# A change to a kernel

A Trainium2 kernel in Tile. Each change is traced through the code before it is run; then its result is given, and at the end why.

## The inputs

From the reference program:

~~~python
D_MODEL = 1024
BATCH = 1
SEQ = 1024
DEPTH = 2
CHUNK = 64
Q_BLOCK = 128
A_WIDTH = D_MODEL // 2
CONV_WIDTH = 31
B_WIDTH = D_MODEL // 2
LRU_BLOCKS = 8
LRU_BLOCK_DIM = B_WIDTH // LRU_BLOCKS
LRU_CONV_WIDTH = 4
LRU_C = 8.0
IN_WIDTH = 2 * A_WIDTH + 2 * B_WIDTH
DIFF_HEADS = D_MODEL // 128
DIFF_HEAD_DIM = 64
DIFF_V_DIM = 2 * DIFF_HEAD_DIM
QK_WIDTH = DIFF_HEADS * 2 * DIFF_HEAD_DIM
V_WIDTH = DIFF_HEADS * DIFF_V_DIM
ROPE_THETA = 10000.0
D_FF = ((8 * D_MODEL // 3 + 255) // 256) * 256
LN_EPS = 1e-5
DN_ALPHA = (2 * DEPTH) ** 0.25
DN_BETA = (8 * DEPTH) ** -0.25
N_EVEN = (DEPTH + 1) // 2
N_ODD = DEPTH // 2
NEG_INF = -1e30
DEPTH_2 = 1
N_MLSTM_HEADS = 4
MLSTM_WIDTH = D_MODEL // 2
V_HEAD_DIM = MLSTM_WIDTH // N_MLSTM_HEADS
QK_HEAD_DIM = V_HEAD_DIM // 2
QK_WIDTH_2 = N_MLSTM_HEADS * QK_HEAD_DIM
N_GATES = 4 * N_MLSTM_HEADS
CHUNK_2 = 128
N_FOURIER_GROUPS = 4
FOURIER_WIDTH = D_MODEL - MLSTM_WIDTH
FOURIER_GROUP_DIM = FOURIER_WIDTH // N_FOURIER_GROUPS
def setup_inputs(seed=0):
    out = dict(first_inputs(seed))
    for name, value in second_inputs(seed + 1).items():
        if name != "x":
            out[name + "_2"] = value
    return out
def setup_inputs(seed=0):
    import zlib
    import numpy as np
    out = dict(_drawn_inputs(seed))
    spreads = {}
    factors = {'even_cnorm_b': 3.012, 'even_b_a': 33.071, 'even_b_x': 8.0, 'odd_subln_g': 3.354}
    for name, (base, spread) in spreads.items():
        noise = np.random.default_rng([zlib.crc32(name.encode()), seed]).standard_normal(out[name].shape)
        drawn = base * np.exp(spread * noise) if base else spread * noise
        out[name] = __import__('jax').numpy.asarray(drawn.astype(out[name].dtype))
    for name, factor in factors.items():
        out[name] = (out[name] * factor).astype(out[name].dtype)
    return out
~~~

## The kernel

This version passes the check below. Parts that the changes do not touch are left out, as marked.

~~~python
import math
from contextlib import ExitStack
import numpy as np
import concourse.bass as bass
import concourse.tile as tile
from concourse import mybir
from concourse.masks import make_identity
F32 = mybir.dt.float32
F32R = mybir.dt.float32r
BF16 = mybir.dt.bfloat16
AF = mybir.ActivationFunctionType
ALU = mybir.AluOpType
AX = mybir.AxisListType
P = 128
S = 1024
D = 1024
KT = D // P
NTT = S // P
H512 = 512
EPS = 1e-5
DN_ALPHA = 4.0 ** 0.25
ALPHA2 = 2.0 ** 0.25
LAMBDA_INIT = 0.8 - 0.6 * math.exp(-0.3)
NF1 = 2816 // P
NF2 = 4096 // P
NEG = -1.0e30
LATE = 0
L2 = 2
DV = 1
LEAD = 2
FA, FB, FC = (4, 4, 3, 3, 3, 3, 2, 2), (4, 4, 4, 4, 1, 2, 2, 2), (2, 2, 2, 2, 1, 1, 1, 1)
ND2 = (2,) * 8
# ... lines 33 to 38 stand in the diff
LE, LO = 2, 2
LV, LF, TV, TF = 6, 4, 5, 3
COLS = {}
_n = 0
for _name, _w in (
    ("b_in", 16), ("conv_w", 124), ("conv_b", 4), ("cnorm_g", 4), ("cnorm_b", 4),
    ("lconv_w", 16), ("lconv_b", 4), ("b_a", 4), ("b_x", 4), ("lam", 4),
    ("subln_g", 1), ("b_ff1", 32), ("norm_w", 4), ("lqk", 4),
    ("c", 8), ("b_ada", 16), ("mix_g0", 8), ("mix_b0", 8), ("ffn_g0", 8), ("ffn_b0", 8), ("mix_g1", 8),
    ("mix_b1", 8),
):
    COLS[_name] = _n
    _n += _w
NCOL = _n
ROWS = ["mix_g0", "mix_b0", "ffn_g0", "ffn_b0", "mix_g1", "mix_b1", "ffn_g1", "ffn_b1",
        "ln1_g", "ln1_b", "ln2_g", "ln2_b", "b_ff2", "b_gate"] + [f"ada{m}" for m in range(6)]
def half(h):
    return slice(h * H512, (h + 1) * H512)
def blk(i):
    return slice(i * P, (i + 1) * P)
class Feat:
    def __init__(self, net):
        self.net, self.halves = net, [None, None]
    def __getitem__(self, h):
        if self.halves[h] is None:
            self.halves[h] = self.net.x16("xh"), self.net.x16("xl")
        return self.halves[h]
    def rows(self, k, i):
        hi, lo = self[i // 4]
        return hi[:, k, blk(i % 4)], lo[:, k, blk(i % 4)]
class Net:
    def __init__(self, ctx, tc, A):
        self.tc, self.nc, self.A = tc, tc.nc, A
        self.n = 0
        self.moments, self.sums = {}, {}
# ... lines 74 to 92 left out
    def name(self, s):
        self.n += 1
        return f"{s}_{self.n}"
    def c(self, name, i=0):
        k = COLS[name] + i
        return self.col[:, k:k + 1]
    def u(self, name, shape=(P, D), dt=F32):
        return self.up.tile(list(shape), dt, tag="u", name=self.name(name))
    def x16(self, name, shape=(P, KT, H512), dt=F32R):
        return self.xp.tile(list(shape), dt, tag="x", name=self.name(name))
    def small(self, name, w):
        return self.mp.tile([P, w], F32, tag=f"s{w}", name=self.name(name), bufs=16 if w <= 2 else (6 if w <= 8 else (2 if w > 16 else 1)))
    def tmp(self, name, bufs=3):
        return self.mp.tile([P, H512], F32, tag="t512", name=self.name(name), bufs=bufs)
    def pa(self, name):
        return self.psa.tile([P, H512], F32, tag="a", name=self.name(name))
    def pb(self, name):
        return self.psb.tile([P, D], F32, tag="b", name=self.name(name))
    def split(self, hi, lo, src):
        self.nc.scalar.copy(hi, src)
        self.nc.vector.tensor_sub(lo, src, hi.bitcast(F32))
    def raw(self, src, shape=(P, D)):
# ... lines 115 to 117 left out
    def wpair(self, r, shape=(P, D), pool=False):
# ... lines 119 to 123 left out
        self.split(hi, lo, r)
        return hi, lo
    def weight(self, src, shape=(P, KT, P), pool=False):
        return self.wpair(self.raw(src, shape), shape, pool)
    def mm3(self, out, l, r, first, last):
        mm = self.nc.tensor.matmul
        mm(out, l[0], r[0], start=first, stop=False)
        mm(out, l[0], r[1], start=False, stop=False)
        mm(out, l[1], r[0], start=False, stop=last)
    def feat_steps(self, out, w, x, h):
        for k in range(KT):
            self.mm3(out, (w[0][:, k, :], w[1][:, k, :]),
                     (x[h][0][:, k, :], x[h][1][:, k, :]), k == 0, k == KT - 1)
            if k % 2:
                yield
    def feat(self, out, w, x, h):
        for _ in self.feat_steps(out, w, x, h):
            pass
    def gb(self, g, b):
        t = []
        for n in (g, b):
            r = ROWS.index(n)
            t.append(self.u("gb"))
            self.nc.sync.dma_start(t[-1], self.A["rows"][r:r + 1, :].to_broadcast([P, D]))
        return t
    def rsqrt(self, out, var, scale, eps):
        nc = self.nc
        nc.gpsimd.tensor_scalar(out, var, scale, eps, op0=ALU.mult, op1=ALU.add)
        nc.gpsimd.tensor_tensor(out, out, self.mhalf[:, :out.shape[-1]], op=ALU.pow)
    def stats(self, t, n):
        nc = self.nc
        parts = (n + H512 - 1) // H512
        st = self.mp.tile([P, parts, 6], F32, tag=f"bn{parts}", name=self.name("st"), bufs=6)
        for j in range(parts):
            nc.vector.bn_stats(st[:, j, :], t[:, j * H512:min(n, (j + 1) * H512)])
        mv = self.small("mv", 2)
        nc.vector.bn_aggr(mv, st)
        rs = self.small("rs", 1)
        self.rsqrt(rs, mv[:, 1:2], 1.0, EPS)
        return mv, rs
    def sum_of(self, t):
        a = self.sums[id(t)] = self.small("sum", 1)
        return a
    def ln_stats(self, t):
        a = self.sums.pop(id(t), None)
        if a is None:
            mv, rs = self.stats(t, D)
            self.moments[id(t)] = mv[:, 0:1], rs, 1.0
            return
        nc = self.nc
        nm, sq, rs = self.small("nm", 1), self.small("sq", 1), self.small("rs", 1)
        (nc.vector if NMV else nc.gpsimd).tensor_scalar(nm, a, -1.0 / D, None, op0=ALU.mult)
        junk = self.mp.tile([P, D], BF16, tag="t512", name=self.name("junk"), bufs=3)
        nc.scalar.activation(junk, t, AF.Square, bias=nm, accum_out=sq)
        self.rsqrt(rs, sq, 1.0 / D, EPS)
        self.moments[id(t)] = nm, rs, -1.0
    def ln_apply(self, t, gb=None, eng=None, out=None, acc=False, on_dve=False):
        nc = self.nc
        o = t if out is None else out
        mu, rs, sign = self.moments.pop(id(t))
        if gb is not None and eng is None:
            nc.vector.scalar_tensor_tensor(o, t, mu, gb[0], op0=ALU.subtract if sign > 0 else ALU.add, op1=ALU.mult)
            nc.vector.scalar_tensor_tensor(o, o, rs, gb[1], op0=ALU.mult, op1=ALU.add,
                                           accum_out=self.sum_of(o) if acc else None)
        elif on_dve:
            nc.vector.tensor_scalar(o, t, mu, rs, op0=ALU.subtract if sign > 0 else ALU.add, op1=ALU.mult)
        else:
            nm = self.small("nm", 1)
            nc.gpsimd.tensor_scalar(nm, mu, -sign, rs, op0=ALU.mult, op1=ALU.mult)
            nc.scalar.activation(o, t, AF.Identity, bias=nm, scale=rs)
            if gb is not None:
                eng[0].tensor_mul(o, o, gb[0])
                eng[1].tensor_add(o, o, gb[1])
    def pipe(self, stages, tiles=range(NTT)):
        n = len(tiles)
        for t in range(n + max(lag for lag, _ in stages)):
            for lag, f in stages:
                if 0 <= t - lag < n:
                    f(tiles[t - lag])
    def to_feat(self, t, i, x, g=None, b=None, nd=4, small=False):
        nc = self.nc
        if small:
            ps = [self.pa("tr") for _ in range(2)]
            pk = [ps[k // 4][:, blk(k % 4)] for k in range(KT)]
        else:
            p = self.pb("tr")
            pk = [p[:, blk(k)] for k in range(KT)]
        for k in range(KT):
            nc.tensor.transpose(pk[k], t[:, blk(k)], self.ident)
        if g is not None:
            f = self.u("f", (P, KT, P))
            for k in range(KT):
                if k < nd:
                    nc.vector.tensor_scalar(f[:, k, :], pk[k], g[:, k:k + 1], b[:, k:k + 1],
                                            op0=ALU.mult, op1=ALU.add)
                else:
                    nc.scalar.activation(f[:, k, :], pk[k], AF.Identity, bias=b[:, k:k + 1],
                                         scale=g[:, k:k + 1])
# ... lines 222 to 224 left out
        self.split(hi[:, :, blk(i % 4)], lo[:, :, blk(i % 4)], f)
# ... lines 226 to 228 left out
    def load_w_out(self, src, k0):
        w = self.x16("woh", (P, 4, D)), self.x16("wol", (P, 4, D))
        for k in range(4):
            r = self.raw(src[:, k0 + k, :])
            self.split(w[0][:, k, :], w[1][:, k, :], r)
        return w
    def y_tile(self):
        y = self.u("y", (P, 2, 4, P), F32R)
        return y[:, 0], y[:, 1]
    def rows_half(self, p, y, w, h, first=True):
        for k in range(4):
            self.mm3(p, (y[0][:, k, :], y[1][:, k, :]),
                     (w[0][:, k, half(h)], w[1][:, k, half(h)]), first and k == 0, k == 3)
    def rows_out(self, y, w):
        p = self.pb("yo")
        for h in range(2):
            self.rows_half(p[:, half(h)], y, w, h)
        return p
    def softplus_small(self, out, y, w, z):
# ... lines 248 to 253 left out
        for d in (15, 13, 11, 9, 7, 5, 3):
            nc.vector.scalar_tensor_tensor(out, out, 1.0 / d, w, op0=ALU.add, op1=ALU.mult)
        nc.vector.scalar_tensor_tensor(out, out, 1.0, z, op0=ALU.add, op1=ALU.mult)
        nc.vector.tensor_scalar_mul(out, out, 2.0)
    def mixer_even(self, xr, xn, start):
        nc, A = self.nc, self.A
        x = Feat(self)
        w0 = []
        for h in range(2):
            w0.append(self.weight(A["w_in0"][4 - 4 * h]))
            for k in range(0, KT, 2):
                r = self.raw(A["xT"][h, :, k:k + 2, :], (P, 2, H512))
                self.split(x[h][0][:, k:k + 2, :], x[h][1][:, k:k + 2, :], r)
        ab = self.small("ab", 4)
        y = self.small("y", 4)
        sp = self.small("sp", 4)
# ... lines 270 to 273 left out
        ev = self.small("ev", 4)
        nc.gpsimd.memset(ev, math.e)
        nc.gpsimd.tensor_tensor(y, ev, ab, op=ALU.pow)
        w2 = self.small("w2", 4)
        self.softplus_small(sp, y, w2, self.small("z", 4))
        nc.vector.tensor_scalar(ab, lam, -1.0, 0.0, op0=ALU.mult, op1=ALU.max)
# ... lines 280 to 283 left out
        def proj(t, evac):
            w = self.weight(A["w_in0"][t])
            for h in range(2):
                p = self.pa("pi")
                self.feat(p, w, x, h)
                evac(p, h)
        ga = [self.u("ga") for _ in range(4)]
        co = [self.u("co") for _ in range(4)]
        wg = self.u("wg", (P, 8, P))
        nc.sync.dma_start(wg, A["w_gates"])
        recs = {}
        def a_proj(c):
            g = ga[c]
            def gate(p, h):
                nc.scalar.activation(g[:, half(h)], p, AF.Sigmoid, bias=self.c("b_in", 4 + c))
# ... lines 299 to 380 left out
        ys, st = {}, {}
        norm, feat = self.mixer_end(xr, xn, "mix_g0", "mix_b0")
        def prep0(i):
# ... lines 384 to 386 left out
            mv, rs = self.stats(p, H512)
            t = st[i] = self.tmp("t")
            nc.vector.tensor_scalar(t, p, mv[:, 0:1], rs, op0=ALU.subtract, op1=ALU.mult)
        def prep1(i):
# ... lines 391 to 394 left out
            for c in range(4):
                nc.scalar.activation(t[:, blk(c)], p[:, blk(c)], AF.Silu, scale=self.c("cnorm_g", c),
                                     bias=self.c("cnorm_b", c))
# ... lines 398 to 416 left out
        more = lambda i: start() if i == NTT - 1 else None
        self.pipe(pre + [(0, lambda i: feat(i - 4)), (LE, prod_a), (LE + ME[0], more), (LE + ME[1], more),
                         (LE + ME[2], more), (LE + 1, norm), (LE + 2, feat)], range(4, 8))
    def mixer_end(self, xr, xn, g, b):
# ... lines 421 to 423 left out
        def feat(i):
            self.to_feat(xr[i], i, xn, self.cols(g), self.cols(b), small=TSM)
# ... lines 426 to 434 left out
        for j, (hh, hl) in enumerate(hs):
# ... lines 436 to 444 left out
    def run_ffn(self, nf, front, down_weight, add, stages, tail, side=None, begin=None, ahead=(), late=LATE):
# ... lines 446 to 492 left out
    def ffn(self, x, xr, layer, stages, tail, side=None):
        nc, A = self.nc, self.A
        wgu, wdn = A[f"w_gu{layer}"], A[f"w_dn{layer}"]
        done = [False] * NTT
        def front(f):
            wg = self.weight(wgu[f, :, 0])
            wu = self.weight(wgu[f, :, 1])
            hh, hl = self.u("hh", dt=F32R), self.u("hl", dt=F32R)
# ... lines 501 to 517 left out
    def tail(self, xr, g, b, after):
# ... lines 519 to 523 left out
        def feat(i):
            if i == 0:
                st["gb"] = self.gb(g, b)
            self.to_feat(xr[i], i, x, self.cols(g), self.cols(b), small=TS0)
            self.nc.vector.tensor_mul(xr[i], xr[i], st["gb"][0])
            self.nc.vector.tensor_add(xr[i], xr[i], st["gb"][1])
        return [(TV, lambda i: after(i, x)), (TF, feat), (1, norm)], x
    def odd_start(self):
        nc, A = self.nc, self.A
        self.spill = self.dram.tile([S, D], F32, name="spill")
        c0 = COLS["lqk"]
        pr = self.small("pr", 2)
# ... lines 536 to 539 left out
        es = self.small("es", 2)
# ... lines 541 to 543 left out
        nc.gpsimd.tensor_tensor(ex, ev, es, op=ALU.pow)
# ... lines 545 to 568 left out
    def mixer_odd(self, x, xr, xn, start):
        nc, A = self.nc, self.A
# ... lines 571 to 576 left out
        def qk(hd):
            sq = [self.u("sq", dt=F32R) for _ in range(2)]
            hh = [self.u("kh", dt=F32R) for _ in range(2)]
            kl = self.u("kl", dt=F32R)
            qkt[hd] = sq, hh, kl
            ws = {}
# ... lines 583 to 585 left out
            for which, h in order:
# ... lines 587 to 589 left out
                scale = 1.0 if which else 0.125
# ... lines 591 to 618 left out
        def scores(hd, i):
            sq, hh, kl = qkt[hd]
            n = P * (i + 1)
            pm, l = [], self.small("l", 2)
# ... lines 623 to 643 left out
        def trans(hd, i):
            pm, r = stage[hd, i]
# ... lines 646 to 655 left out
        def pv(hd, i):
# ... lines 657 to 669 left out
            rs = self.small("rs", 1)
# ... lines 671 to 677 left out
        def heads4(i, h0):
# ... lines 679 to 685 left out
            p3 = pt.rearrange("p (k t) -> p k t", k=4)
# ... lines 687 to 709 left out
        for _ in qk(0):
# ... lines 711 to 743 left out
        for _ in last:
            pass
        norm, feat = self.mixer_end(xr, xn, "mix_g1", "mix_b1")
        more = lambda i: start() if i == NTT - 1 else None
        self.pipe([(0, lambda i: heads4(i, 4)), (LO + MO[0], more), (LO + 2, feat), (LO + 1, norm), (LO, o_prod),
                   (LO + MO[1], more), (LO + MO[2], more)])
    def ada(self):
        nc, A = self.nc, self.A
        self.mod = self.cst.tile([P, 16], F32, name="mod")
        self.modd = self.dram.tile([6, D], F32, name="modd")
# ... lines 754 to 756 left out
        for m in range(6):
            acc = self.u("acc")
            for k in range(KT):
                yield
                r = self.raw(A["w_ada"][m, :, k, :])
                if k == 0:
                    nc.vector.tensor_scalar_mul(acc, r, ca[:, 0:1])
                else:
                    nc.vector.scalar_tensor_tensor(acc, r, ca[:, k:k + 1], acc, op0=ALU.mult, op1=ALU.add)
            yield
            add = 1.0 if m in (1, 2, 4, 5) else 0.0
            if m < 2:
                p = self.pa("pm")
                for j in range(KT):
                    nc.tensor.matmul(p[:, j:j + 1], acc[:, blk(j)], self.ones[:, 0:1], start=True, stop=True)
# ... lines 772 to 774 left out
            else:
                p = self.pb("pm")
                for h in range(2):
                    nc.tensor.matmul(p[:, half(h)], self.ones, acc[:, half(h)], start=True, stop=True)
                r = self.rp.tile([P, D], F32, tag="raw", name=self.name("raw"))
                k = ROWS.index(f"ada{m}")
                nc.sync.dma_start(r[0:1, :], A["rows"][k:k + 1, :])
                nc.vector.scalar_tensor_tensor(r[0:1, :], p[0:1, :], add, r[0:1, :], op0=ALU.add, op1=ALU.add)
                nc.sync.dma_start(self.modd[m:m + 1, :], r[0:1, :])
    def mod_row(self, m):
        r = self.u("mrow")
        self.nc.sync.dma_start(r, self.modd[m:m + 1, :].to_broadcast([P, D]))
        return r
    def b2_tail(self, xr):
        nc, A = self.nc, self.A
        self.spill2 = self.dram.tile([S, D], F32, name="spill2")
        st, x = {}, Feat(self)
        def norm1(i):
            if i == 0:
                st["gb"] = self.gb("ffn_g1", "ffn_b1")
            self.ln_apply(xr[i], st["gb"], acc=True)
            nc.sync.dma_start(self.spill2[blk(i), :], xr[i])
        def norm2(i):
            self.ln_apply(xr[i], on_dve=N2)
        def feat(i):
            if i == 0:
                st["w"] = self.v2_weights(0)
                self.v1 = []
            self.to_feat(xr[i], i, x, self.mod[:, 8:16], self.mod[:, 0:8], ND2[i], TS)
        def vals(i):
            self.v2_tile(x, st["w"], i, 0)
        stats = lambda i: self.ln_stats(xr[i])
        return [(1, stats), (L2, stats), (LV, vals), (LF, feat), (1, norm1), (L2, norm2)], x
    def v2_weights(self, q):
        return [self.weight(self.A["w_v2"][q, :, 4 * j:4 * j + 4, :], (P, 4, 2 * P)) for j in range(2)]
    def v2_tile(self, x, w, i, q):
        p = self.pa("pv")
        for k in range(KT):
            self.mm3(p[:, :256], x.rows(k, i),
                     (w[k // 4][0][:, k % 4, :], w[k // 4][1][:, k % 4, :]), k == 0, k == KT - 1)
        h = 0
        while h < 2:
            n = 4 * i + 2 * q + h
            run = min(2 - h, 7 - n % 7)
            if n // 7 == len(self.v1):
                t = self.u("v1", (P, 7, P + 1))
                self.nc.gpsimd.memset(t[:, :, P:P + 1], 1.0)
                self.v1.append(t)
# ... lines 823 to 825 left out
    def block2_mix(self, x):
        nc, A = self.nc, self.A
        spill, v1 = self.spill2, self.v1
        ogd = self.dram.tile([4, P, S], F32, name="ogd")
        zd = self.dram.tile([4, P, S], F32, name="zd")
        yfd = self.dram.tile([4, P, S], F32, name="yfd")
# ... lines 832 to 835 left out
        w = self.weight(A["w_g2"], (P, KT, 40))
        for h in range(2):
            p = self.pa("pg")
            for k in range(KT):
                self.mm3(p[0:40, :], (w[0][:, k, :], w[1][:, k, :]),
                         (x[h][0][:, k, :], x[h][1][:, k, :]), k == 0, k == KT - 1)
            nc.scalar.copy(gr[0:40, half(h)], p[0:40, :])
# ... lines 843 to 847 left out
        def s64():
            k = next(n64)
            return gt_[:, k // 2, 64 * (k % 2):64 * (k % 2) + 64]
        g0 = self.small("g0", 16)
        r13 = ROWS.index("b_gate")
        nc.sync.dma_start(g0, A["rows"][r13:r13 + 1, 0:16].to_broadcast([P, 16]))
        pt = self.pa("pt")
        for i in range(NTT):
            nc.tensor.transpose(pt[:, 40 * i:40 * i + 40], gr[0:40, blk(i)], self.ident[0:40, 0:40])
        p3 = pt[:, 0:320].rearrange("p (t g) -> p t g", g=40)
        gi, gf, ex, y, lw, sp, gz = (s64() for _ in range(7))
        nc.vector.tensor_tensor(f3(gi), p3[:, :, 0:8], g0[:, 0:8].unsqueeze(1).to_broadcast([P, 8, 8]), op=ALU.add)
        nc.vector.tensor_tensor(f3(gf), p3[:, :, 32:40], g0[:, 8:16].unsqueeze(1).to_broadcast([P, 8, 8]), op=ALU.add)
# ... lines 861 to 872 left out
        for src, dst in ((gf, RF), (gi, RI)):
            zf, zb = s64(), s64()
            nc.gpsimd.memset(zf, 0.0)
            nc.gpsimd.memset(zb, 0.0)
            nc.gpsimd.tensor_copy(f3(zf)[:, :, 0:4], f3(src)[:, :, 0:4])
            nc.gpsimd.tensor_copy(f3(zb)[:, :, 4:8], f3(src)[:, :, 4:8])
            p = self.pb("pz")
            for c in range(8):
                nc.tensor.matmul(p[0:8, blk(c)], f3(zf)[:, c, :], self.ident, start=True, stop=False)
                nc.tensor.matmul(p[0:8, blk(c)], f3(zb)[:, 7 - c, :], jrev, start=False, stop=True)
            nc.scalar.copy(dst[0:8, :], p[0:8, :])
# ... lines 884 to 889 left out
        pm, pw = self.u("pm", dt=F32R), self.u("pw", dt=F32R)
        for t in (pm, pw):
            nc.gpsimd.memset(t[0:40, :].bitcast(F32), 0.0)
        dec = self.small("dec", 8)
        nc.gpsimd.memset(ST, 0.0)
        nc.vector.tensor_tensor_scan(B[0:8, :], mk[0:8, :], RF[0:8, :], 0.0, op0=ALU.mult, op1=ALU.add)
# ... lines 896 to 899 left out
        mp = self.small("mprev", 8)
        nc.vector.memset(mp[0:8, 0:1], 0.0)
        nc.vector.tensor_add(mp[0:8, 1:8].unsqueeze(2), ch(M)[:, 0:7, P - 1:P], ch(B)[:, 0:7, P - 1:P])
        nc.vector.tensor_sub(ch(RF), mp[0:8, :].unsqueeze(2).to_broadcast([8, 8, P]), ch(M))
        nc.scalar.activation(RF[0:8, :], RF[0:8, :], AF.Exp)
        for t, src, sign in ((pw, RF, 1.0), (pm, M, -1.0)):
            nc.scalar.mul(t[0:8, :], src[0:8, :], sign)
            nc.vector.scalar_tensor_tensor(t[32:40, :], src[0:8, :], sign, t[0:8, :].bitcast(F32),
                                           op0=ALU.mult, op1=ALU.subtract)
            nc.vector.tensor_copy(t[64:104, :], t[0:40, ::-1])
        nc.vector.tensor_add(B[0:8, :], B[0:8, :], M[0:8, :])
        nc.scalar.activation(ST[32:40, :], B[0:8, :], AF.Exp, scale=-1.0)
        nc.vector.tensor_sub(ch(RI), ch(ST), ch(M)[:, :, P - 1:P].to_broadcast([8, 8, P]))
        nc.scalar.activation(ST[64:72, :], RI[0:8, :], AF.Exp)
        nc.vector.tensor_sub(mp[0:8, :].unsqueeze(2), mp[0:8, :].unsqueeze(2), ch(M)[:, :, P - 1:P])
# ... lines 915 to 917 left out
        TM = [self.u("TM", (P, 8, P)) for _ in range(2)]
        sm, sw = self.u("sm", (P, 8, P), F32R), self.u("sw", (P, 4, P), F32R)
        cm = self.u("cm")
        def proj_steps(t, evac):
            w = self.weight(A["w_in2"][t])
            for h in range(2):
                p = self.pa("pi")
                self.feat(p, w, x, h)
                evac(p, h)
                yield
        def proj(t, evac):
            for _ in proj_steps(t, evac):
                pass
        kq = [self.u("kq") for _ in range(4)]
        kT, qT = kq[:2], kq[2:]
        def kq_proj(t):
            proj(t, lambda p, h: nc.scalar.mul(kq[t][:, half(h)], p, 0.125 if t >= 2 else 1.0))
# ... lines 935 to 937 left out
        for t in (sm, sw):
            nc.gpsimd.memset(t[0:40].bitcast(F32), 0.0)
        for o in (0, 32):
            i8 = self.ident[o:o + 8, o:o + 8].unsqueeze(2)
            nc.vector.tensor_copy(sm[o:o + 8], i8.to_broadcast([8, 8, P]))
# ... lines 943 to 945 left out
        for t in (sm, sw):
            nc.vector.tensor_copy(t[64:104], t[0:40])
        mask = cm[:, 0:256].rearrange("p (d t) -> p d t", d=2)
        nc.sync.dma_start(mask, A["mask"])
        nc.sync.dma_start(cm[:, 256:512].rearrange("p (a b) -> p a b", a=2), A["dft_c"])
        CC, SS = cm[:, 256:384], cm[:, 384:512]
        z3 = cm[:, 512:1024].rearrange("p (g t) -> p g t", g=4)
        nc.gpsimd.memset(z3, 0.0)
        kq_proj(2)
        for src, t in ((ST, TM[0]), (STr, TM[1])):
            p = self.pb("ptm")
            for j in range(8):
                nc.tensor.transpose(p[:, blk(j)], src[:, blk(j)], self.ident)
            nc.scalar.copy(t, p.rearrange("p (j g) -> p j g", g=P))
        tm = lambda d, j, q, r: TM[d][:, j, 32 * q + r:32 * q + r + 1]
        kq_proj(3)
        pd = self.pa("pd")
        dcol = self.small("dcol", 32)
# ... lines 964 to 967 left out
        for pr in range(2):
            p = self.pb("pk")
            for j in range(8):
                nc.tensor.transpose(p[:, blk(j)], kT[pr][:, blk(j)], self.ident)
            t = self.u("ktok", (P, 8, P))
            nc.scalar.copy(t, p.rearrange("p (j g) -> p j g", g=P))
            ktok.append(t)
        for g in range(4):
            d, pr = g // 2, g % 2
            rows = slice(64 * d, 64 * d + 40)
            p = self.pb("pw")
            for h in range(2):
                nc.tensor.matmul(p[:, half(h)], sw[rows, g, :], pw[rows, half(h)], start=True, stop=True)
            t = self.u("qs")
            nc.vector.tensor_mul(t, p, qT[pr])
            qs.append(t)
        C = [self.u("C", (P, 7, P + 1)) for _ in range(4)]
        def states():
            for c in range(7):
                for g in range(4):
                    d, pr = g // 2, g % 2
                    cs = C[g]
                    j = 7 - c if d else c
                    p = self.pb("pc")[:, 0:H512]
                    kw = self.small("kw", P)
                    for e in range(2):
                        r = 2 * g + e
                        nc.vector.tensor_scalar(kw[:, 64 * e:64 * e + 64], ktok[pr][:, j, 64 * e:64 * e + 64],
                                                tm(d, j, 2, r), None, op0=ALU.mult)
                        nc.tensor.matmul(p[64 * e:64 * e + 64, 0:P + 1], kw[:, 64 * e:64 * e + 64],
                                         vv(j, 2 * pr + e), start=True, stop=True)
                    if c == 0:
                        nc.scalar.copy(cs[:, 0, :], p[:, 0:P + 1])
                    else:
                        nc.vector.scalar_tensor_tensor(cs[:, c, :], cs[:, c - 1, :],
                                                       dcol[:, 8 * g + c:8 * g + c + 1],
                                                       p[:, 0:P + 1], op0=ALU.mult, op1=ALU.add)
                    yield
        zs = self.small("zs", 8)
        def feats():
            for g in range(4):
                def evz(p, h):
                    z = self.tmp("z")
# ... lines 1011 to 1078 stand in the diff
                    p = self.pa("pu")
                    for g in range(4):
                        last = not (a == 1 and q == 0)
                        nc.tensor.matmul(p[:, blk(g)], zz[g][:, a, blk(q)], m, start=True, stop=last)
                        if not last:
# ... lines 1084 to 1090 stand in the diff
                    for a in range(2):
                        self.mm3(acc[g], (u4(q, 0)[:, a, blk(g)], u4(q, 1)[:, a, blk(g)]),
                                 (dt[0][:, a, :], dt[1][:, a, :]), q == 0 and a == 0, q == 3 and a == 1)
# ... lines 1094 to 1100 stand in the diff
                p, y = acc[g], self.tmp("y")
                nc.vector.tensor_copy(y[:, 0:1], p0[:, g:g + 1])
                nc.scalar.copy(y[:, 1:512], p[:, 0:511])
                nc.sync.dma_start(yfd[g, :, 0:512], y)
                y = self.tmp("y")
                nc.scalar.copy(y[:, 0:1], p[:, 511:512])
                nc.vector.tensor_copy(y[0:64, 1:], p[64:128, 510::-1])
                nc.vector.tensor_copy(y[64:128, 1:], p[0:64, 510::-1])
                nc.scalar.copy(y[0:1, 1:], p[0:1, 510::-1])
# ... lines 1110 to 1155 stand in the diff
            for h in range(4):
                st = self.mp.tile([P, 6], F32, tag="bn4", name=self.name("st"), bufs=4)
                nc.vector.bn_stats(st, hh[h])
# ... lines 1159 to 1187 stand in the diff
                                           accum_out=self.sum_of(xr[i]) if S2 else None)
        def norm1(i):
            self.ln_apply(xr[i], gb, acc=S3)
        def norm2(i):
            t = self.u("h2")
# ... lines 1193 to 1199 stand in the diff
        x = Feat(self)
        for i in range(NTT):
            self.to_feat(h2[i], i, x)
        g2 = self.mod_row(5)
        r12 = ROWS.index("b_ff2")
        b2 = self.u("b2")
        nc.sync.dma_start(b2, A["rows"][r12:r12 + 1, :].to_broadcast([P, D]))
        nc.gpsimd.tensor_mul(b2, b2, g2)
        cnt = [0] * NTT
        st = {}
        def front(f):
            w1 = self.weight(A["w_f1"][f])
            hh, hl = self.u("hh", dt=F32R), self.u("hl", dt=F32R)
            for h in range(2):
                p = self.pa("pf")
                self.feat(p, w1, x, h)
                t = self.tmp("t")
                nc.scalar.activation(t, p, AF.Relu, bias=self.c("b_ff1", f))
                nc.vector.tensor_mul(t, t, t)
                self.split(hh[:, half(h)], hl[:, half(h)], t)
                yield hh, hl
        def down_weight(f):
            r = self.raw(A["w_f2"][f])
            nc.gpsimd.tensor_mul(r, r, g2)
            return self.wpair(r, pool=True)
        def add(i, p, last):
            nc.vector.scalar_tensor_tensor(xr[i], xr[i], 1.0 if cnt[i] else ALPHA2, p, op0=ALU.mult, op1=ALU.add,
                                           accum_out=self.sum_of(xr[i]) if last and S4 else None)
            if cnt[i] == 2:
                nc.gpsimd.tensor_add(xr[i], xr[i], b2)
            cnt[i] += 1
        def norm(i):
# ... lines 1232 to 1234 left out
            nc.sync.dma_start(out[blk(i), :], xr[i])
        run = self.run_ffn(NF2, front, down_weight, add, [(1, lambda i: self.ln_stats(xr[i])), (1, norm)], 3)
        next(run)
        next(run)
def layout(inp):
# ... lines 1240 to 1244 left out
    out["xT"] = f(x.T.reshape(KT, P, 2, H512).transpose(2, 1, 0, 3))
# ... lines 1246 to 1252 left out
    wg = np.zeros((P, 8, P), np.float32)
    for j, n in enumerate(("even_w_a", "even_w_x")):
        for c in range(4):
            wg[0:64, 4 * j + c, 0:64] = g[n][0, 2 * c]
            wg[64:128, 4 * j + c, 64:128] = g[n][0, 2 * c + 1]
    out["w_gates"] = wg
    for l in range(2):
        a, b = tiles(g["ffn_w_gate"][l], P), tiles(g["ffn_w_up"][l], P)
        out[f"w_gu{l}"] = f(np.stack([a, b], axis=2))
        out[f"w_dn{l}"] = f(g["ffn_w_down"][l].reshape(NF1, P, D))
    wq = g["odd_w_qkv"][0]
    q, k = tiles(wq[:, :D], P), tiles(wq[:, D:2 * D], P)
    out["w_qk"] = f(np.stack([q, k], axis=1).reshape(16, P, KT, P))
    out["w_v"] = tiles(wq[:, 2 * D:], 2 * P)
# ... lines 1267 to 1287 left out
    put("norm_w", g["mlstm_norm_w_2"][0])
    put("c", g["c_2"][0])
    put("b_ada", g["b_ada_2"][0][:2 * D])
    for j, n in enumerate(("q1", "q2", "k1", "k2")):
# ... lines 1292 to 1298 left out
    rows = np.zeros((len(ROWS), D), np.float32)
    for l in range(2):
        rows[4 * l] = g["mix_ln_g"][l]
        rows[4 * l + 1] = g["mix_ln_b"][l]
        rows[4 * l + 2] = g["ffn_ln_g"][l]
        rows[4 * l + 3] = g["ffn_ln_b"][l]
    for j, n in enumerate(("ln1_g", "ln1_b", "ln2_g", "ln2_b", "b_ff2")):
        rows[8 + j] = g[n + "_2"][0]
    rows[14:20] = g["b_ada_2"][0].reshape(6, D)
    rows[13, :16] = g["b_gate_2"][0].reshape(4, 4)[[0, 2, 1, 3]].reshape(16)
    out["rows"] = rows
    out["w_ada"] = f(g["w_ada_2"][0].reshape(KT, P, 6, D).transpose(2, 1, 0, 3))
    w = g["w_in_2"][0]
    out["w_in2"] = tiles(np.concatenate([w[:, 256:512], w[:, 0:256], w[:, 1536:2048], w[:, 1024:1536]], axis=1), P)
    out["w_v2"] = tiles(w[:, 512:1024], 2 * P)
    wg = np.zeros((D, 40), np.float32)
    for j, (src, dst) in enumerate(((0, 0), (8, 4), (4, 32), (12, 36))):
        wg[:, dst:dst + 4] = w[:, 2048 + src:2048 + src + 4]
    out["w_g2"] = kmaj(wg)
    fr = np.concatenate([np.arange(64), [64], np.arange(127, 64, -1)])
    perm = np.concatenate([np.arange(512)] + [512 + P * q_ + fr for q_ in range(4)])
    out["w_out2"] = kmaj(f(g["w_out_2"][0][perm]))
    out["w_f1"] = tiles(g["w_ff1_2"][0], P)
    out["w_f2"] = f(g["w_ff2_2"][0].reshape(NF2, P, D))
# ... lines 1323 to 1325 left out
    sc = 1.0 / math.sqrt(S * P)
    th = 2.0 * math.pi / P
    cc = sc * np.concatenate([np.cos(th * ch * cd), np.cos(th * ch * ce)], axis=1)
    sd = np.sin(th * ch * cd) * (cd > 0)
    ss = sc * np.concatenate([-sd, sd], axis=1)
    out["dft_c"] = f(np.stack([cc, ss], axis=1))
    t = np.arange(512, dtype=np.int64)[:, None]
    s_ = np.arange(1, 513, dtype=np.int64)[None, :]
    ang = 2.0 * math.pi * ((t * s_) % S) / S
    ct, st = np.cos(ang), np.sin(ang)
    st[:, 511] = 0.0
    st[0] = (-1.0) ** s_[0]
# ... lines 1338 to 1342 left out
    out["mask"] = msk
    return out
def build(tc, A, out):
    with ExitStack() as ctx:
        net = Net(ctx, tc, A)
        xr, x = [], Feat(net)
        stages, xo = net.tail(xr, "ffn_g0", "ffn_b0", net.odd_after(xr))
        run = net.ffn(x, xr, 0, stages, 3)
        net.mixer_even(xr, x, next(run))
        next(run)
        xr, x = [], Feat(net)
        stages, x2 = net.b2_tail(xr)
        run = net.ffn(x, xr, 1, stages, T2, net.ada())
        net.mixer_odd(xo, xr, x, next(run))
        next(run)
        xr, h2 = net.block2_mix(x2)
        net.block2_ff(xr, h2, out)
def kernel(**inputs):
    import concourse.bacc as bacc
    from concourse.bass_utils import run_bass_kernel_spmd
    nc = bacc.Bacc("TRN2", target_bir_lowering=False, num_devices=1)
    arrays = layout(inputs)
    A = {}
    for n, a in arrays.items():
        A[n] = nc.dram_tensor(n, a.shape, mybir.dt.from_np(a.dtype), kind="ExternalInput").ap()
    out = nc.dram_tensor("y", (S, D), F32, kind="ExternalOutput").ap()
# ... lines 1369 to 1371 left out
    return r.results[0]["y"].reshape(1, S, D)
~~~

## The check

Each version is built for the chip and then run in the instruction-level simulator with its race detector on. The run must end, and the outputs must be finite and agree with the reference within bounds. A version can fail by a data race, a semaphore race, a deadlock, NaN or inf, wrong values, a read of memory that it has not written, or a refusal by the build. The simulator fills memory that was never written with NaN and refuses most reads of bytes that still belong to an earlier tile. Tile gives a tile its slot at its first write; tiles of one tag take their slots in the order in which the code first writes them, while other ready work may be reordered; a deadlock over slots is found when the kernel is built.

## Change 1, to the kernel above

~~~diff
--- before.py
+++ after.py
@@ -33,6 +33,10 @@
 TS, TS0, TSM, T2 = True, False, True, 3
 SE, SO, S2, S3, S4 = 1, 0, 1, 0, 1
 NC1 = 0
+EY = 2
+FF = (2, 2, 2, 2, 2, 2, 1, 1, 2, 1, 1, 2, 1, 1, 2, 1)
+FW = (0, 0, 0, 0, 0, 0, 1, 1, 1, 1, 1, 1, 1, 1, 0, 0)
+FE = (1, 1, 1, 1, 1, 1, 1, 1, 1, 1, 1, 1, 1, 1, 1, 1)
 AF0, AS = 8, (0, 0, 0)
 ME, MO = (0, 1, 2), (1, 0, 2)
 NMV, N2 = 0, 1
@@ -1011,68 +1015,73 @@
                     nc.scalar.activation(z, p, AF.Identity, accum_out=zs[:, 2 * g + h:2 * g + h + 1])
                     nc.sync.dma_start(zd[g, :, half(h)], z)
                 yield from proj_steps(4 + g, evz)
-            for g in range(4):
-                def evo(p, h):
-                    t = self.tmp("og")
-                    nc.scalar.activation(t, p, AF.Sigmoid)
-                    nc.sync.dma_start(ogd[g, :, half(h)], t)
-                yield from proj_steps(8 + g, evo)
-        sg = states()
-        for _ in feats():
-            for _ in range(2):
-                next(sg, None)
-        for _ in sg:
-            pass
-        sc, zq = (self.x16(n, (P, 4, D), F32) for n in ("sc", "zq"))
-        uv = [self.x16("uv", (P, 4, D)) for _ in range(2)]
-        u4 = lambda q, l: uv[l][:, q, :].rearrange("p (a c) -> p a c", a=2)
-        zz = [zq[:, g, :].rearrange("p (a t) -> p a t", a=2) for g in range(4)]
+            for gs in ((0,), (1,), (2, 3)):
+                ws_ = [self.weight(A["w_in2"][8 + g]) for g in gs]
+                for h in range(2):
+                    for g, w in zip(gs, ws_):
+                        p, t = self.pa("pi"), self.tmp("og")
+                        self.feat(p, w, x, h)
+                        nc.scalar.activation(t, p, AF.Sigmoid)
+                        nc.scalar.mul(t, t, self.c("norm_w", g))
+                        nc.sync.dma_start(ogd[g, :, half(h)], t)
+                        yield (g, h) == (3, 0)
         H = {}
         def weights(pr, e, dst):
+            es = slice(64 * e, 64 * e + 64)
             for d in range(2):
                 r = 4 * d + 2 * pr + e
                 rows = slice(64 * d, 64 * d + 40)
-                p = self.pb("pmb")
+                t = dst[d]
                 for h in range(2):
-                    nc.tensor.matmul(p[:, half(h)], sm[rows, r, :], pm[rows, half(h)], start=True, stop=True)
-                t = dst[d]
-                for j in range(8):
-                    nc.vector.scalar_tensor_tensor(t[:, blk(j)], p[:, blk(j)], tm(d, j, 0, r), mask[:, d, :],
-                                                   op0=ALU.add, op1=ALU.add)
+                    p = self.pa("pmb")
+                    nc.tensor.matmul(p, sm[rows, r, :], pm[rows, half(h)], start=True, stop=True)
+                    for j in range(4):
+                        nc.vector.scalar_tensor_tensor(t[:, blk(4 * h + j)], p[:, blk(j)], tm(d, 4 * h + j, 0, r),
+                                                       mask[:, d, :], op0=ALU.add, op1=ALU.add)
                 nc.scalar.activation(t, t, AF.Exp)
-            es = slice(64 * e, 64 * e + 64)
-            p = self.pb("ps")
-            for j in range(8):
-                nc.tensor.matmul(p[:, blk(j)], kT[pr][es, blk(j)], qT[pr][es, blk(j)], start=True, stop=True)
-            for d in range(2):
-                nc.vector.tensor_mul(dst[d], dst[d], p)
+                yield
+            for h in range(2):
+                p = self.pa("ps")
+                for j in range(4):
+                    b = blk(4 * h + j)
+                    nc.tensor.matmul(p[:, blk(j)], kT[pr][es, b], qT[pr][es, b], start=True, stop=True)
+                for d in range(2):
+                    nc.vector.tensor_mul(dst[d][:, half(h)], dst[d][:, half(h)], p)
+                yield
         def heads(pr, ws):
             hp = H[pr] = [self.u("H", (P, 4, 2 * P)) for _ in range(2)]
             for j in range(8):
-                for d in range(2):
-                    g = 2 * d + pr
-                    c = 7 - j if d else j
-                    p = self.pb("pn")
-                    for e in range(2):
-                        o = p[:, e * H512:e * H512 + P + 1]
-                        es = slice(64 * e, 64 * e + 64)
+                for e in range(2):
+                    es = slice(64 * e, 64 * e + 64)
+                    p3 = self.pa("pn").rearrange("p (d v) -> p d v", d=2)
+                    for d in range(2):
+                        g, c = 2 * d + pr, 7 - j if d else j
+                        o = p3[:, d, 0:P + 1]
                         nc.tensor.matmul(o, ws[e][d][:, blk(j)], vv(j, 2 * pr + e), start=True, stop=(c == 0))
                         if c > 0:
                             nc.tensor.matmul(o, qs[g][es, blk(j)], C[g][es, c - 1, :], start=False, stop=True)
-                    p3 = p.rearrange("p (e v) -> p e v", v=H512)
                     dn = self.small("dn", 2)
-                    nc.scalar.activation(dn.unsqueeze(2), p3[:, :, P:P + 1], AF.Abs)
-                    r0 = 2 * g
-                    nc.vector.tensor_max(dn, dn, TM[d][:, j, 32 + r0:32 + r0 + 2])
+                    for d in range(2):
+                        r = 32 + 4 * d + 2 * pr + e
+                        nc.vector.scalar_tensor_tensor(dn[:, d:d + 1], p3[:, d, P:P + 1], -1.0,
+                                                       TM[d][:, j, r:r + 1], op0=ALU.mult, op1=ALU.max)
+                    nc.vector.tensor_max(dn, dn, p3[:, :, P])
                     nc.vector.reciprocal(dn, dn)
-                    for e in range(2):
-                        o = hp[j // 4][:, j % 4, e * P:(e + 1) * P]
-                        if d == 0:
-                            nc.vector.tensor_scalar_mul(o, p3[:, e, 0:P], dn[:, e:e + 1])
-                        else:
-                            nc.vector.scalar_tensor_tensor(o, p3[:, e, 0:P], dn[:, e:e + 1], o,
-                                                           op0=ALU.mult, op1=ALU.add)
+                    o = hp[j // 4][:, j % 4, e * P:(e + 1) * P]
+                    nc.vector.tensor_scalar_mul(o, p3[:, 0, 0:P], dn[:, 0:1])
+                    nc.vector.scalar_tensor_tensor(o, p3[:, 1, 0:P], dn[:, 1:2], o, op0=ALU.mult, op1=ALU.add)
                     yield
+        def fold():
+            for g in range(4):
+                za, zb = self.tmp("za"), self.tmp("zb")
+                nc.sync.dma_start(za, zd[g, :, 0:512])
+                nc.sync.dma_start(zb, zd[g, :, 512:1024])
+                t = zz[g]
+                nc.vector.tensor_add(t[:, 0, 1:], za[:, 1:512], zb[:, 511:0:-1])
+                nc.vector.tensor_sub(t[:, 1, 1:], za[:, 1:512], zb[:, 511:0:-1])
+                nc.gpsimd.tensor_copy(t[:, 0, 0:1], za[:, 0:1])
+                nc.gpsimd.memset(t[:, 1, 0:1], 0.0)
+                nc.gpsimd.tensor_copy(z3[:, g, 0:1], zb[:, 0:1])
         def fourier():
             for q in range(4):
                 for a, m in ((0, CC), (1, SS)):
@@ -1084,7 +1093,8 @@
                             nc.tensor.matmul(p[:, blk(g)], z3[:, g, :], CC, start=False, stop=True)
                     self.split(u4(q, 0)[:, a, :], u4(q, 1)[:, a, :], p)
                     yield
-            acc = [self.pa("pf") for _ in range(4)]
+            acc2 = [self.pb("pf") for _ in range(2)]
+            acc = [acc2[g // 2][:, half(g % 2)] for g in range(4)]
             for q in range(4):
                 dt = self.weight(A["dft_t"][q], (P, 2, H512))
                 for g in range(4):
@@ -1094,7 +1104,7 @@
                     yield
             zt = self.small("zt", 4)
             nc.vector.tensor_reduce(zt.unsqueeze(2), zs.rearrange("p (g h) -> p g h", h=2), axis=AX.X, op=ALU.add)
-            p0 = self.pb("p0")
+            p0 = self.pa("p0")
             for g in range(4):
                 nc.tensor.matmul(p0[:, g:g + 1], CC, zt[:, g:g + 1], start=True, stop=True)
             for g in range(4):
@@ -1110,46 +1120,76 @@
                 nc.scalar.copy(y[64:65, 1:], p[64:65, 510::-1])
                 nc.sync.dma_start(yfd[g, :, 512:1024], y)
                 yield
-        ws = [[sc[:, 2 * e + d, :] for d in range(2)] for e in range(2)]
-        weights(0, 0, ws[0])
-        for g in range(4):
-            za, zb = self.tmp("za"), self.tmp("zb")
-            nc.sync.dma_start(za, zd[g, :, 0:512])
-            nc.sync.dma_start(zb, zd[g, :, 512:1024])
-            t = zz[g]
-            nc.vector.tensor_add(t[:, 0, 1:], za[:, 1:512], zb[:, 511:0:-1])
-            nc.vector.tensor_sub(t[:, 1, 1:], za[:, 1:512], zb[:, 511:0:-1])
-            nc.gpsimd.tensor_copy(t[:, 0, 0:1], za[:, 0:1])
-            nc.gpsimd.memset(t[:, 1, 0:1], 0.0)
-            nc.gpsimd.tensor_copy(z3[:, g, 0:1], zb[:, 0:1])
-        weights(0, 1, ws[1])
+        sg, ws = states(), None
+        for free in feats():
+            for _ in range(2):
+                next(sg, None)
+            if free:
+                for _ in sg:
+                    pass
+                sc = self.x16("sc", (P, 4, D), F32)
+                ws = [[sc[:, 2 * e + d, :] for d in range(2)] for e in range(2)]
+                wg = (s_ for e in range(2) for s_ in weights(0, e, ws[e]))
+            elif ws:
+                for _ in range(4):
+                    next(wg, None)
+        for _ in wg:
+            pass
+        zq = self.x16("zq", (P, 4, D), F32)
+        uv = [self.x16("uv", (P, 4, D)) for _ in range(2)]
+        u4 = lambda q, l: uv[l][:, q, :].rearrange("p (a c) -> p a c", a=2)
+        zz = [zq[:, g, :].rearrange("p (a t) -> p a t", a=2) for g in range(4)]
+        fold()
         fg = fourier()
+        ws1 = [[zq[:, 2 * e + d, :] for d in range(2)] for e in range(2)]
+        wg = (s_ for e in range(2) for s_ in weights(1, e, ws1[e]))
         for n, _ in enumerate(heads(0, ws)):
-            next(fg, None)
-            if n % 2:
+            for _ in range(FF[n]):
                 next(fg, None)
-        ws1 = [[self.u("W") for d in range(2)] for e in range(2)]
-        weights(1, 0, ws1[0])
-        for _ in range(2):
-            next(fg, None)
-        weights(1, 1, ws1[1])
-        for _ in fg:
+            for _ in range(FW[n]):
+                next(wg, None)
+        for _ in wg:
             pass
-        hg = heads(1, ws1)
-        next(hg)
-        w = [self.load_w_out(A["w_out2"], k) for k in (4, 0)]
-        for _ in hg:
+        ys, w = {}, []
+        def gather(i):
+            oy = self.u("oy", (P, 2, 4, P))
+            nc.sync.dma_start(oy[:, 0], ogd[:, :, blk(i)].rearrange("h p t -> p h t"))
+            nc.sync.dma_start(oy[:, 1], yfd[:, :, blk(i)].rearrange("h p t -> p h t"))
+            yf = self.y_tile()
+            self.split(*yf, oy[:, 1])
+            ys[i] = [yf, oy, None]
+        def prod_f(i):
+            p, y = self.pb("yo"), ys[i][0]
+            ys[i][2] = p
+            for h in range(2):
+                for k in range(4):
+                    self.mm3(p[:, half(h)], (y[0][:, k, :], y[1][:, k, :]),
+                             (w[0][0][:, k, half(h)], w[0][1][:, k, half(h)]), k == 0, False)
+                    if k % 2:
+                        yield
+        def early():
+            for _ in fg:
+                yield
+            w.append(self.load_w_out(A["w_out2"], 4))
+            for i in range(EY):
+                gather(i)
+            yield
+            for i in range(EY):
+                yield from prod_f(i)
+        eg = early()
+        for n, _ in enumerate(heads(1, ws1)):
+            for _ in range(FE[n]):
+                next(eg, None)
+        for _ in eg:
             pass
+        w.append(self.load_w_out(A["w_out2"], 0))
         g1 = self.mod_row(2)
         gb = self.gb("ln1_g", "ln1_b")
         rows = (self.mod_row(4), self.mod_row(3))
-        xr, h2, ys, oys = [], [], {}, {}
-        def gather(i):
-            yf, ym = self.y_tile(), self.y_tile()
-            oy = self.u("oy", (P, 2, 4, P))
-            nc.sync.dma_start(oy[:, 0], ogd[:, :, blk(i)].rearrange("h p t -> p h t"))
-            nc.sync.dma_start(oy[:, 1], yfd[:, :, blk(i)].rearrange("h p t -> p h t"))
-            self.split(*yf, oy[:, 1])
+        xr, h2 = [], []
+        def moments(i):
+            if i >= EY:
+                gather(i)
             mv = self.small("mv4", 8)
             m3 = mv.rearrange("p (h t) -> p h t", t=2)
             hh = [H[h // 2][i // 4][:, i % 4, (h % 2) * P:(h % 2 + 1) * P] for h in range(4)]
@@ -1159,29 +1199,30 @@
                 nc.vector.bn_aggr(m3[:, h, :], st)
             rs = self.small("rs4", 4)
             self.rsqrt(rs, m3[:, :, 1], 1.0, EPS)
-            ys[i] = yf, ym, oy, m3, rs, hh
+            nm = self.small("nm4", 4)
+            nc.vector.scalar_tensor_tensor(nm, m3[:, :, 0], -1.0, rs, op0=ALU.mult, op1=ALU.mult)
+            ys[i].append((nm, rs, hh))
             xr.append(self.u("xr"))
             nc.sync.dma_start(xr[i], spill[blk(i), :])
         def prep(i):
-            yf, ym, oy, m3, rs, hh = ys[i]
+            oy, (nm, rs, hh) = ys[i][1], ys[i].pop()
             for h in range(4):
-                nc.vector.tensor_scalar(hh[h], hh[h], m3[:, h, 0:1], rs[:, h:h + 1],
-                                        op0=ALU.subtract, op1=ALU.mult)
+                nc.scalar.activation(hh[h], hh[h], AF.Identity, bias=nm[:, h:h + 1], scale=rs[:, h:h + 1])
             p = self.pa("pt")
             for h in range(4):
                 nc.tensor.transpose(p[:, blk(h)], hh[h], self.ident)
-            t = self.tmp("t")
-            for h in range(4):
-                nc.vector.scalar_tensor_tensor(t[:, blk(h)], p[:, blk(h)], self.c("norm_w", h), oy[:, 0, h, :],
-                                               op0=ALU.mult, op1=ALU.mult)
-            self.split(*ym, t.rearrange("p (h t) -> p h t", h=4))
+            t, ym = self.tmp("t"), self.y_tile()
+            t3 = t.rearrange("p (h t) -> p h t", h=4)
+            nc.vector.tensor_mul(t3, p.rearrange("p (h t) -> p h t", h=4), oy[:, 0])
+            self.split(*ym, t3)
+            ys[i].append(ym)
         def prod(i):
-            p, y = self.pb("yo"), ys.pop(i)[:2]
-            for n in range(2):
-                for h in range(2):
-                    for k in range(4):
-                        self.mm3(p[:, half(h)], (y[n][0][:, k, :], y[n][1][:, k, :]),
-                                 (w[n][0][:, k, half(h)], w[n][1][:, k, half(h)]), n + k == 0, n + k == 4)
+            if ys[i][2] is None:
+                for _ in prod_f(i):
+                    pass
+            p, y = ys[i][2], ys.pop(i)[3]
+            for h in range(2):
+                self.rows_half(p[:, half(h)], y, w[1], h, False)
             t = self.u("gm")
             nc.vector.tensor_mul(t, p, g1)
             nc.vector.scalar_tensor_tensor(xr[i], xr[i], ALPHA2, t, op0=ALU.mult, op1=ALU.add,
@@ -1193,7 +1234,7 @@
             self.ln_apply(xr[i], rows, (nc.gpsimd, nc.gpsimd), t)
             h2.append(t)
         stats = lambda i: self.ln_stats(xr[i])
-        self.pipe([(3, stats), (4, stats), (1, prep), (3, norm1), (4, norm2), (2, prod), (0, gather)])
+        self.pipe([(3, stats), (4, stats), (1, prep), (3, norm1), (4, norm2), (2, prod), (0, moments)])
         return xr, h2
     def block2_ff(self, xr, h2, out):
         nc, A = self.nc, self.A
~~~

### Trace

1. Hunks in order.
- Constants `EY`, `FF`, `FW`, `FE`: interleave counts.
- `feats`: gate projections regrouped, `norm_w` folded into `t`, yields a `free` flag; tags `a`, `t512`, DRAM `ogd`.
- `weights` becomes a generator, PSUM from `pb` to `pa`.
- `heads`: one `pa` bank per (j, e), both directions in it; `dn` without Abs.
- `fold` becomes a function.
- `fourier`: `acc` moves to two `pb` tiles, `p0` to `pa`.
- Driver: `sc` (tag `x`) written during `feats`; `ws1` now views of `zq`; `gather`, `prod_f`, `early` run beside `heads(1)`.
- `moments`, `prep`, `prod`: normalisation on ScalarE, product in two parts.

2. Tag `x` slots during `feats`. `x` holds four tiles (`xh`, `xl` per half). The pool size is left out. Yield order of the second loop: (0,0), (0,1), (1,0), (1,1), (2,0), (3,0), (2,1), (3,1). `free` is true at (3,0), the last read of `x[0]`. `sc` is first written after the (2,1) yield, and both half-0 slots depend only on earlier instructions. `zq` and `uv` are first written after `feats` ends: `sc`, `zq`, `uv[0]`, `uv[1]` make four, as before.

3. `states` against `weights`. 8+6 = 14 yields up to `free`, two steps each, give 28 = 7×4 steps; `for _ in sg` closes it. `weights(0,e)` yields 4 times, 8 in all, drawn 4+4. The name `wg` is bound in the `free` branch before `elif ws` uses it.

4. `ws1` over `zq`: does `weights(1)` overwrite `zz` before `fourier` reads it? The first Fourier loop has 8 yields (q×a) and holds every `zz` read. `FF[0..3]` = 2 each gives 8 steps by n=3; `FW` is first nonzero at n=6. The writes follow the reads in trace order on one tile, and Tile adds the WAR edge. `FW` sums to 8, matching the 8 steps.

5. Fourier count. Yields: 8 + 16 + 4 = 28 (the yield at the g level of the second loop, by its indentation). `FF` sums to 12+2+4+4+2+1 = 25: 2×6, then 1,1,2,1,1,2,1,1,2,1 = 13, total 25. So step 25 (g=0 of the last loop, with `p0`) runs at n=15; three steps remain for `early`.

6. `p0` in tag `a`. It is written at step 25 and read by `nc.vector.tensor_copy(y[:, 0:1], p0[:, g:g + 1])` through step 28, at n=2 of `heads(1)`. Meanwhile `heads(1)` takes one `pn` per trip, each released by its own VectorE reads. The old code held four `pa("pf")` at once, so tag `a` has at least four slots; `p0` plus a rotating `pn` fits. The four `p0` matmuls each have `start=True` on separate columns and nothing accumulates.

7. Tag `b`. `acc2` takes two tiles (four banks). With `a` at four banks of eight, `b` has at most two slots. From `acc2`'s first write to step 28 no other `pb` is requested: `weights` and `heads` use `pa`, `p0` moved. Each `acc[g]` is a whole bank, `half(g % 2)`, so the four open groups never share a bank. `prod_f(0)` and `prod_f(1)` start after `fg` is exhausted and take both slots. They are released by `nc.vector.tensor_mul(t, p, g1)` in `prod(0)` at t=2 and `prod(1)` at t=3. Between them `moments` and `prep` use only `pa("pt")`. `prod_f(2)` is traced at t=4, after both releases.

8. Accumulation in `heads`. `p3[:, 0, 0:129]` covers columns 0..128, `p3[:, 1, 0:129]` columns 256..384, same bank. The Trainium skill, "PSUM — Partial Sum Buffer", states that a starting matmul clears the written bits of the whole bank, not the data, and that matmuls complete in program order. Trip j=0: d=0 has c=0, single matmul; d=1 has c=7, start then accumulate. Trip j=3: d=0 start, accumulate, finished; d=1 start clears the bits, data of d=0 stays, its own columns are set, accumulate. Trip j=7: d=1 has c=0. The d=0 group is always closed before the second start, so the sums hold.

9. `dn`. `max(-p, TM)` then `max(·, p)` equals `max(|p|, TM)`. Old column: 32 + 2g + e = 32 + 4d + 2pr + e, equal to the new `r`. Each instruction has one PSUM input; `dn` and `TM` start at partition 0. All readers of `pn` are VectorE.

10. `weights` halves. `p[:, blk(j)]` of half h pairs with `t[:, blk(4h+j)]` and `tm(d, 4h+j, 0, r)`: same columns as before. For e=0 and e=1 the score matmuls use different row tiles but separate `pa` tiles; inside one `pn` tile, full-row matmuls alternate with one `es` only, as `es` is fixed per tile. The old code put full-row and `es` matmuls on the same output for accumulation; the printed lines add no second row tile to a bank.

11. `load_w_out(…, 4)` needs two `x` slots. `sc` is released after `heads(0)`, `uv[0]`, `uv[1]` after step 24; `zq` lives through `heads(1)`. Two slots are free at n=3. `load_w_out(…, 0)` follows `heads(1)`, when `zq` is released: four live. `w[0]` is rows 4..7 with `yf`, `w[1]` rows 0..3 with `ym`, as in the old `(4, 0)` order.

12. `early` count. Three Fourier yields (n=0..2), one after the gathers (n=3), 4 per `prod_f`, 8 in all: 12 of 16. `gather(0..1)` reads `yfd` after all its writes are traced, and `ogd` after `feats`.

13. The split product. `prod_f` opens each bank with `k == 0`, last False; `rows_half(..., False)` has `first and k == 0` false and stops at k=3. No other start touches those banks while the tile is live.

14. `ys` bookkeeping. `[yf, oy, None]`; `moments` appends the tuple; `prep` reads `[1]` and pops the tuple, appends `ym` at index 3; `prod` reads `[2]`, then `ys.pop(i)[3]`. Left-to-right evaluation keeps this valid.

15. Arithmetic. `hh*rs + (-mean*rs)` equals the old form. `norm_w` column g is per partition, and `t` has head g's channels on partitions, as did `p[:, blk(h)]`. `nc.scalar.mul(t, t, AP)` passes a `[128,1]` scale, which the Trainium skill, "ScalarE: Activation LUTs", gives as a legal scale operand; whether `mul` accepts it in the builder is not printed.

16. Small tags. `s4` has 6 slots: `rs4`, `nm4` live one stage; `prep(t-1)` precedes `moments(t)`. Older `s4` tiles and `zt` are finished. `t512` (3 slots): `za`, `zb` together, otherwise single.

17. Tag `u`. Four `W` tiles are gone; two `oy` and two `yf` are live during `heads(1)` instead, and `ym` is allocated later. Peak unchanged by that count; the pool size is left out.

18. Weighing. No printed line shows a certain fault. The riskiest access is the overwrite of `zq` by `weights(1)`, closed by `FW` starting at n=6 after the eight `zz` steps; next is the shared `pn` bank, closed by group order. Residual risk lies in slot counts of tags `u` and `x` (build deadlock) and the AP form of `scalar.mul`. The forecast is a pass.

Verdict before the run: it passes the check (chance of passing: 77 in 100).

### Result

The version passed the check.

## Why change 1 passed

A near version failed with a data race:

~~~text
PsumBankConflict: PSUM bank conflict (core 0): PE WRITE(pn_3186_19488) and the earlier PE WRITE(pn_3186_19488) both use PSUM bank 3, partitions 0-31, and nothing orders them: the earlier instruction is PE instruction #11972 and engine PE is only synchronized with PE instructions through #11965. PSUM collision: two Tensor Engine matmuls from different row tiles (stationary operands at SBUF partitions 0 and 64, tiling mode 64x128) write the same PSUM bank quadrant (partitions 0-127 and 0-127) without ordering. The PE array runs different row tiles of one tiling mode concurrently; on trn2 this is NRT error 1004 (PSUM_COLLISION) at 4 or more fp32 columns per matmul and silently wrong sums at 1-2 [cut]
~~~

From that version to this one:

~~~diff
--- before.py
+++ after.py
@@ -1052,28 +1052,23 @@
             hp = H[pr] = [self.u("H", (P, 4, 2 * P)) for _ in range(2)]
             for j in range(8):
-                for d in range(2):
-                    g = 2 * d + pr
-                    c = 7 - j if d else j
-                    p = self.pa("pn")
-                    p3 = p.rearrange("p (e v) -> p e v", v=256)
-                    for e in range(2):
-                        o = p3[:, e, 0:P + 1]
-                        es = slice(64 * e, 64 * e + 64)
+                for e in range(2):
+                    es = slice(64 * e, 64 * e + 64)
+                    p3 = self.pa("pn").rearrange("p (d v) -> p d v", d=2)
+                    for d in range(2):
+                        g, c = 2 * d + pr, 7 - j if d else j
+                        o = p3[:, d, 0:P + 1]
                         nc.tensor.matmul(o, ws[e][d][:, blk(j)], vv(j, 2 * pr + e), start=True, stop=(c == 0))
                         if c > 0:
                             nc.tensor.matmul(o, qs[g][es, blk(j)], C[g][es, c - 1, :], start=False, stop=True)
                     dn = self.small("dn", 2)
-                    r0 = 2 * g
-                    nc.vector.scalar_tensor_tensor(dn, p3[:, :, P], -1.0, TM[d][:, j, 32 + r0:32 + r0 + 2],
-                                                   op0=ALU.mult, op1=ALU.max)
+                    for d in range(2):
+                        r = 32 + 4 * d + 2 * pr + e
+                        nc.vector.scalar_tensor_tensor(dn[:, d:d + 1], p3[:, d, P:P + 1], -1.0,
+                                                       TM[d][:, j, r:r + 1], op0=ALU.mult, op1=ALU.max)
                     nc.vector.tensor_max(dn, dn, p3[:, :, P])
                     nc.vector.reciprocal(dn, dn)
-                    for e in range(2):
-                        o = hp[j // 4][:, j % 4, e * P:(e + 1) * P]
-                        if d == 0:
-                            nc.vector.tensor_scalar_mul(o, p3[:, e, 0:P], dn[:, e:e + 1])
-                        else:
-                            nc.vector.scalar_tensor_tensor(o, p3[:, e, 0:P], dn[:, e:e + 1], o,
-                                                           op0=ALU.mult, op1=ALU.add)
+                    o = hp[j // 4][:, j % 4, e * P:(e + 1) * P]
+                    nc.vector.tensor_scalar_mul(o, p3[:, 0, 0:P], dn[:, 0:1])
+                    nc.vector.scalar_tensor_tensor(o, p3[:, 1, 0:P], dn[:, 1:2], o, op0=ALU.mult, op1=ALU.add)
                     yield
         def fold():
~~~

The riskiest place is the `pn` tile in `heads`, shrunk from a two-bank `pb` tile to one `pa` bank. The accumulating matmul takes `qs[g][es, blk(j)]` as stationary operand on 64 partitions, starting at 0 for e=0 and at 64 for e=1.

The near version kept `for e in range(2)` inside one `self.pa("pn")`, so both row tiles wrote one bank. Its message says so: two PE writes to `pn_3186_19488`, stationary operands at partitions 0 and 64, tiling mode 64x128, which only the `qs`/`C` matmuls for e=0 and e=1 fit.

The rule comes from the message and from the Trainium skill, "PSUM — Partial Sum Buffer", which agree: different row tiles of one tiling mode may not write one bank and quadrant unordered.

Before the change, `p[:, e * H512:e * H512 + P + 1]` gave each e its own bank. Here `for e in range(2)` stands outside `p3 = self.pa("pn")`, so `es` is fixed per tile and only d varies.

The d=1 `start=True` clears the bank's written bits only after the d=0 group has closed.

The pass comes from the simulator; the chip is not run.

The trace in hindsight. Step 10 decided it: `es` is fixed per `pn` tile, so one bank sees one 64-row tile. Step 8 closed the shared-bank accumulation.

Step 5's 25 holds, and both of its sums group `FF` rightly.

Step 11's "Two slots are free at n=3" is an undercount: `sc`, `uv[0]` and `uv[1]`, which it lists itself, make three, and two are needed.

Step 16's "otherwise single" is false: `prep`'s `t` and `ln_stats`' `junk` share tag `t512` in the closing pipe and can be live together, within 3 slots.

Steps 2, 6, 7, 11 and 17 rested on left-out pool sizes; the loops that step 5 counted are printed. The pass settles the slot doubts for `u` and `x` and the builder's acceptance of `nc.scalar.mul` with a column operand.

To carry over. When a two-bank PSUM tile is shrunk to one bank, list the start partition and row count of every matmul's stationary operand writing it. Two different row tiles of one tiling mode need separate PSUM banks or quadrants, or an explicit order.
